# A change to a kernel

A Trainium2 kernel in Tile. Each change is traced through the code before it is run; then its result is given, and at the end why.

## The inputs

From the reference program:

~~~python
D_MODEL = 2048
BATCH = 1
SEQ = 512
DEPTH = 1
N_MIXERS = 4
D_FF = 4 * D_MODEL
NORM_EPS = 1e-6
FNET_GROUPS = 8
FNET_GC = D_MODEL // FNET_GROUPS
CONV_WIDTH = 31
GRID_W = 64
NA_HEADS = 16
NA_HEAD_DIM = D_MODEL // NA_HEADS
NA_WIN_H = 8
NA_WIN_W = 16
NA_QCOLS = 16
NA_KBAND = 2 * NA_WIN_W
S5_GC = 16
S5_GROUPS = D_MODEL // S5_GC
S5_STATE = 64
kernel_name = "hybrid_fnet_conformer_natten_s5_encoder"
~~~

The reference program's inputs, by name, type and shape:

~~~text
x: float32 [1, 512, 2048]
mix_norm: float32 [1, 2048]
fnet_w: float32 [1, 2048, 2048]
fnet_b: float32 [1, 2048]
conv_w_in: float32 [0, 2048, 4096]
conv_b_in: float32 [0, 4096]
conv_w_dw: float32 [0, 31, 2048]
conv_b_dw: float32 [0, 2048]
conv_ln_g: float32 [0, 2048]
conv_ln_b: float32 [0, 2048]
conv_w_out: float32 [0, 2048, 2048]
conv_b_out: float32 [0, 2048]
na_w_qkv: float32 [0, 2048, 6144]
na_q_gain: float32 [0, 128]
na_k_gain: float32 [0, 128]
na_rpb: float32 [0, 16, 15, 31]
na_w_o: float32 [0, 2048, 2048]
s5_w_in: float32 [0, 2048, 2048]
s5_a_re: float32 [0, 2, 128, 64]
s5_a_im: float32 [0, 2, 128, 64]
s5_log_dt: float32 [0, 2, 128]
s5_b_re: float32 [0, 2, 128, 64, 16]
s5_b_im: float32 [0, 2, 128, 64, 16]
s5_c_re: float32 [0, 2, 128, 16, 64]
s5_c_im: float32 [0, 2, 128, 16, 64]
s5_d: float32 [0, 128, 16]
s5_w_glu: float32 [0, 2048, 4096]
mlp_norm: float32 [1, 2048]
mlp_w1: float32 [1, 2048, 8192]
mlp_w2: float32 [1, 8192, 2048]
~~~

## The kernel

This version passes the check below.

~~~python
from contextlib import ExitStack
import numpy as np
import concourse.bass as bass
import concourse.tile as tile
from concourse import mybir
from concourse._compat import with_exitstack
F32 = mybir.dt.float32
F32R = mybir.dt.float32r
AF = mybir.ActivationFunctionType
ALU = mybir.AluOpType
P = 128
S = 512
D = 2048
DFF = 8192
G = 8
GC = D // G
EPS = 1e-6
NP = 258
NQ = 256
NT = P + 2 + P
NF = D // P
NE = 8
ZR = 40
AHEAD = 2
WARM = 10
WL0_AFTER = 11
FOLDS = (4, 5, 6, 7)
LOWS = (9, 9)
START = "zxc"
ADDED = (0, 1, 2)
SUM_AT = 5
HIGH0 = (6, 7)
SPLIT_WX = 11
X_COLS = 3
X_SPLIT = 5
HIGH1 = 2
LOW1 = (3, 3)
RAW_V = (0, 2, 4)
ORDERED = (mybir.EngineType.PE, mybir.EngineType.Activation, mybir.EngineType.DVE, mybir.EngineType.Pool)
NU = 64
BLK = 7 * 256
T1, T3, T2, T4, B11, B21, B22, B12 = range(8)
PRODUCTS = (("P1", 0, 0, B11), ("P2", 0, 1, B21), ("P4", 0, 2, T4), ("P6", 1, 2, T2), ("P7", 1, 0, T3), ("P5", 1, 1, T1), ("P3", 1, 3, B22))
ORTHO = 1.0 / float(np.sqrt(S * GC))
_A = np.arange(128)
_B = np.r_[128, 255:128:-1]
_GROUPS = np.arange(G)[:, None] * GC
_COLS = (_GROUPS[:, :, None] + np.stack([_A, _B])[None]).ravel()
_HALF = np.arange(128)
_FIRST = np.r_[_HALF, 128, 256 - _HALF[1:]]
_ORDER = np.r_[_FIRST, S - _FIRST[1:], 256]
_C1 = [("cc", P + 1), ("ss", P - 1)]
_C2 = [("tab", 4 * NT), ("zq", 1), ("sx", 1)]
_C3 = [("ex", G * P)]
def _offsets(parts):
    off, at = {}, 0
    for name, n in parts:
        off[name] = at
        at += n
    return off, at
def _constants():
    c = np.arange(P)
    odd = (c % 2).astype(np.float64)
    cc = np.cos(2 * np.pi * ((c[:, None] * c[None, :]) % GC) / GC)
    cc[0] = 1 - odd
    cc[:, 0] = 1 - odd
    ss = np.sin(2 * np.pi * ((c[:, None] * c[None, :]) % GC) / GC)
    c1 = [cc, odd[:, None], ss[:, 1:]]
    kp = np.r_[_HALF, 128, 0]
    kq = np.r_[128, _HALF[1:]]
    tabs = []
    for t in range(4):
        n = _ORDER.reshape(2, P, 2)[t // 2, :, t % 2, None]
        tabs += [np.cos(2 * np.pi * ((n * kp) % S) / S) * ORTHO, np.sin(2 * np.pi * ((n * kq) % S) / S) * ORTHO]
    zq = np.ones((P, 1))
    zq[0] = 0.0
    sx = np.where((np.arange(P)[:, None] % 16) < G, 1.0, -1.0)
    c2 = [*tabs, zq, sx]
    ex = np.zeros((P, G, P))
    for g in range(G):
        ex[g, g] = odd
        ex[32 + g, g] = odd
    c3 = [ex.reshape(P, G * P)]
    return [np.concatenate(v, 1).astype(np.float32) for v in ([np.eye(P)], c1, c2, c3)]
@with_exitstack
def fnet_mlp_kernel(ctx: ExitStack, tc, xt, xz, g2t, bt, wl, wx, w1, w2, c0, c1, c2, c3, act_d, out):
    nc = tc.nc
    small = ctx.enter_context(tc.tile_pool(name="small", bufs=1))
    wraw = ctx.enter_context(tc.tile_pool(name="wraw", bufs=2))
    wspl = ctx.enter_context(tc.tile_pool(name="wspl", bufs=2))
    tmp = ctx.enter_context(tc.tile_pool(name="tmp", bufs=1))
    mix = ctx.enter_context(tc.tile_pool(name="mix", bufs=2))
    ps = ctx.enter_context(tc.tile_pool(name="ps", bufs=8, space=bass.MemoryType.PSUM))
    keep = ctx.enter_context(tc.tile_pool(name="keep", bufs=1))
    def f32(t):
        return t.bitcast(F32)
    def bank():
        return ps.tile([P, 512], F32, name="ps")
    def load_w(src):
        raw = wraw.tile([P, D], F32, name="raw", tag="raw")
        nc.sync.dma_start(out=raw, in_=src)
        return raw
    def w_tiles():
        hi = wspl.tile([P, D], F32R, name="w_hi", tag="w_hi")
        lo = wspl.tile([P, D], F32R, name="w_lo", tag="w_lo")
        return hi, lo
    def split_w(raw, hi=None, lo=None):
        if hi is None:
            hi, lo = w_tiles()
        nc.scalar.copy(out=hi, in_=raw)
        nc.vector.tensor_tensor(out=lo, in0=raw, in1=f32(hi), op=ALU.subtract)
        return hi, lo
    def mm3(out_ps, l_hi, l_lo, r_hi, r_lo, start, stop):
        nc.tensor.matmul(out_ps, l_hi, r_hi, start=start, stop=False)
        nc.tensor.matmul(out_ps, l_hi, r_lo, start=False, stop=False)
        nc.tensor.matmul(out_ps, l_lo, r_hi, start=False, stop=stop)
    def rsqrt(v, r, y, t):
        nc.scalar.activation(out=t, in_=v, func=AF.Sqrt)
        nc.vector.reciprocal(out=y, in_=t)
        nc.vector.tensor_tensor(out=t, in0=y, in1=y, op=ALU.mult)
        nc.vector.tensor_tensor(out=t, in0=t, in1=v, op=ALU.mult)
        nc.vector.tensor_scalar(out=t, in0=t, scalar1=-0.5, scalar2=1.5, op0=ALU.mult, op1=ALU.add)
        nc.vector.tensor_tensor(out=r, in0=y, in1=t, op=ALU.mult)
        return r
    def in_program_order(first):
        info = mybir.DependencyInfo(mybir.DependencyClass.NoSync, mybir.DependencyReason.DATA)
        ahead = {}
        for ins in nc.cur_bb.bb.instructions[first:]:
            if ins.engine in ORDERED:
                if ins.engine in ahead:
                    tc.add_manual_dep(ins, ahead[ins.engine], info, reason="program order")
                ahead[ins.engine] = ins.name
    start = len(nc.cur_bb.bb.instructions)
    warm = small.tile([P, 1], F32, name="warm")
    nc.vector.memset(warm, 1.0)
    nc.scalar.activation(out=warm, in_=warm, func=AF.Sqrt)
    all_ones = small.tile([P, P], F32, name="all_ones")
    nc.vector.memset(all_ones, 1.0)
    idle_ps = bank()
    for _ in range(WARM):
        nc.tensor.matmul(idle_ps[:, :P], all_ones, all_ones, start=True, stop=True)
    sums = tmp.tile([P, D], F32, name="sums")
    c0_sb = small.tile([P, P + NF], F32, name="c0_sb")
    g2_sb = small.tile([P, NF], F32, name="g2_sb")
    b_sb = small.tile([P, NF], F32, name="b_sb")
    blk_a = ctx.enter_context(tc.tile_pool(name="blk_a", bufs=3, side="right"))
    def columns(n):
        t = blk_a.tile([P, 3602], F32R, name="cols", tag="blk_a")
        at = 0
        def take(w):
            nonlocal at
            at += w
            return t[:, at - w:at]
        return take
    take = [columns(i) for i in range(3)]
    p_hi = [take[0](NP) for g in range(G)]
    p_lo = [take[1](NP) for g in range(G)]
    qs = [take[g // 5](NQ) for g in range(15)] + [take[2](NQ)]
    q_hi, q_lo = qs[:G], qs[G:]
    xs = take[0](NP)
    wxs = take[2](D)
    ph = tc.alloc_tile_pool(name="ph", bufs=1, side="right")
    ph2 = tc.alloc_tile_pool(name="ph2", bufs=2, side="right")
    o1, n1 = _offsets(_C1)
    o2, n2 = _offsets(_C2)
    o3, n3 = _offsets(_C3)
    ident, g1_sb = c0_sb[:, :P], c0_sb[:, P:]
    c1_sb = ph.tile([P, n1], F32, name="c1_sb")
    c2_sb = ph.tile([P, n2], F32, name="c2_sb")
    ex_r = ph.tile([P, G * P], F32R, name="ex_r")
    x3 = [keep.tile([P, 3, S], F32, name="x3", tag="x3", bufs=5) for _ in range(5)]
    x1 = [x3[f // 3][:, f % 3] for f in range(NF - 1)] + [keep.tile([P, S], F32, name="x15", tag="x15")]
    xz_sb = ph.tile([P, 2 * S + 2], F32, name="xz_sb")
    z8 = ph.tile([P, S], F32R, name="z8")
    wx_raw = ph.tile([P, 256], F32, name="wx_raw")
    wx_hi = ph.tile([P, 256], F32R, name="wx_hi")
    wx_lo = ph.tile([P, 256], F32R, name="wx_lo")
    early_raw = []
    nc.sync.dma_start(out=c0_sb, in_=c0)
    nc.scalar.dma_start(out=x1[1], in_=xt[P:2 * P, :])
    for what in START:
        if what == "x":
            nc.sync.dma_start(out=x1[0], in_=xt[0:P, :])
        elif what == "z":
            nc.scalar.dma_start(out=xz_sb[0:ZR], in_=xz)
        elif what == "c":
            nc.sync.dma_start(out=c1_sb, in_=c1)
    for f in range(2, NF):
        nc.sync.dma_start(out=x1[f], in_=xt[f * P:(f + 1) * P, :])
        if f == WL0_AFTER:
            early_raw.append(load_w(wl[0]))
    nc.vector.memset(f32(ex_r), 0.0)
    nc.vector.memset(f32(z8), 0.0)
    nc.gpsimd.memset(f32(wxs), 0.0)
    nc.gpsimd.dma_start(out=ex_r[0:ZR], in_=c3[0:ZR, o3["ex"]:o3["ex"] + G * P])
    for t in [*p_hi, *p_lo, xs]:
        nc.gpsimd.memset(f32(t)[:, 257:NP], 0.0)
    nc.sync.dma_start(out=c2_sb, in_=c2)
    nc.sync.dma_start(out=wx_raw, in_=wx.rearrange("r (b c) -> (r b) c", b=8))
    early_raw.append(load_w(wl[1]))
    ccx = c1_sb[:, o1["cc"]:o1["cc"] + P + 1]
    ssx = c1_sb[:, o1["ss"]:o1["ss"] + P - 1]
    tab = c2_sb[:, o2["tab"]:o2["tab"] + 4 * NT]
    zq = c2_sb[:, o2["zq"]:o2["zq"] + 1]
    sx = c2_sb[:, o2["sx"]:o2["sx"] + 1]
    def chunk(v, t):
        return v.rearrange("p (h k q) -> p h q k", h=2, q=2)[:, t // 2, t % 2]
    H = D // 2
    raw = ph.tile([P, G, 4, 256], F32, name="raw")
    ms = ph.tile([P, 4, G], F32, name="ms")
    ones = ph.tile([P, 2], F32, name="ones")
    nc.vector.memset(ones, 1.0)
    nc.vector.memset(ms, 0.0)
    quads = [wspl.tile([P, D], F32, name=f"sq{i}", tag=("w_hi", "w_lo")[i]) for i in range(2)]
    added = [quads[i // 4][:, i % 4 * S:(i % 4 + 1) * S] for i in range(8)]
    def add_squares(g):
        if g in ADDED:
            i = 2 * ADDED.index(g)
            for k in (0, 1):
                if i + k:
                    nc.vector.tensor_tensor(out=added[0], in0=added[0], in1=added[i + k], op=ALU.add)
    def square_sums():
        vp = bank()[:, :8]
        for t in range(4):
            nc.tensor.matmul(vp[:, 2 * t:2 * t + 2], chunk(added[0], t), ones, start=True, stop=True)
        nc.vector.tensor_copy(out=ms[:, :, ADDED[0]], in_=vp.rearrange("p (t k) -> p t k", k=2)[:, :, 0])
    def transposes(g):
        if g in ADDED:
            return None
        tp = [bank(), bank()]
        for i in range(2):
            for t in range(4):
                o = (t % 2) * 256 + i * P
                nc.tensor.transpose(out=tp[t // 2][:, o:o + P], in_=chunk(x1[2 * g + i], t), identity=ident)
        return tp
    def squares(g, tp):
        if g in ADDED:
            i = 2 * ADDED.index(g)
            for k in (0, 1):
                nc.scalar.activation(out=added[i + k], in_=x1[2 * g + k], func=AF.Square)
            return
        for t in range(4):
            v = tp[t // 2][:, t % 2 * 256:t % 2 * 256 + 256]
            nc.scalar.activation(out=v, in_=v, func=AF.Square, accum_out=ms[:, t, g:g + 1])
    def fold_channels(g):
        xa, xb = x1[2 * g], x1[2 * g + 1]
        s = ph2.tile([P, S], F32, name="s", tag="s")
        ee = ph2.tile([P, S], F32, name="ee")
        oo = ph2.tile([P, S], F32, name="oo")
        ga = g1_sb[:, 2 * g:2 * g + 1]
        nc.scalar.mul(out=s, in_=xb, mul=g1_sb[:, 2 * g + 1:2 * g + 2])
        nc.vector.scalar_tensor_tensor(out=oo, in0=xa, scalar=ga, in1=s, op0=ALU.mult, op1=ALU.subtract)
        zeros = zero_rows() if g == 0 else iter([])
        next(zeros, None)
        nc.vector.scalar_tensor_tensor(out=ee, in0=xa, scalar=ga, in1=s, op0=ALU.mult, op1=ALU.add)
        next(zeros, None)
        return ee, oo
    def zero_rows():
        z0, z1 = xz_sb[0:ZR, 0:S], xz_sb[0:ZR, S:2 * S]
        nc.scalar.mul(out=z1, in_=z1, mul=xz_sb[0:ZR, 2 * S + 1:2 * S + 2])
        nc.vector.scalar_tensor_tensor(
            out=z0, in0=z0, scalar=xz_sb[0:ZR, 2 * S:2 * S + 1], in1=z1, op0=ALU.mult, op1=ALU.subtract
        )
        yield
        nc.scalar.copy(out=z8[0:ZR], in_=z0)
        nc.vector.tensor_tensor(out=z8[32:ZR], in0=z0[32:ZR], in1=f32(z8)[32:ZR], op=ALU.subtract)
        yield
    def channel_dft(g, ee, oo):
        banks = [bank(), bank()]
        for t in range(4):
            o = (t % 2) * 256 + P + 1
            nc.tensor.matmul(banks[t // 2][:, o:o + P - 1], chunk(oo, t), ssx, start=True, stop=True)
        yield
        for t in range(4):
            o = (t % 2) * 256
            pb = banks[t // 2]
            nc.tensor.matmul(pb[:, o:o + P + 1], chunk(ee, t), ccx, start=True, stop=False)
            nc.tensor.matmul(pb[:, o:o + P], chunk(z8, t), ex_r[:, g * P:(g + 1) * P], start=False, stop=True)
        yield banks
    def keep_raw(g, banks):
        for h in range(2):
            copy = nc.vector.tensor_copy if h == 0 and g in RAW_V else nc.scalar.copy
            copy(out=raw[:, g, 2 * h:2 * h + 2], in_=banks[h].rearrange("p (t k) -> p t k", t=2))
    def split_wx():
        nc.scalar.copy(out=wx_hi, in_=wx_raw)
        nc.vector.tensor_tensor(out=wx_lo, in0=wx_raw, in1=f32(wx_hi), op=ALU.subtract)
        for o, part in ((0, wx_hi), (32, wx_hi), (64, wx_lo)):
            nc.gpsimd.dma_start(out=wxs[o:o + 2 * G].rearrange("r (b c) -> r b c", b=8), in_=part)
    def scale_tables():
        mv = ph.tile([P, 4], F32, name="mv")
        nc.vector.reduce_sum(out=mv, in_=ms, axis=mybir.AxisListType.X)
        nc.vector.tensor_scalar(out=mv, in0=mv, scalar1=1.0 / D, scalar2=EPS, op0=ALU.mult, op1=ALU.add)
        r1 = rsqrt(mv, *(ph.tile([P, 4], F32, name=f"{v}1") for v in ("r", "y", "t")))
        for t in (1, 0, 2, 3):
            ts = tab[:, t * NT:(t + 1) * NT]
            if t % 3:
                nc.vector.tensor_scalar(out=ts, in0=ts, scalar1=r1[:, t:t + 1], scalar2=None, op0=ALU.mult)
            else:
                nc.scalar.mul(out=ts, in_=ts, mul=r1[:, t:t + 1])
    def parity_products(lhs, lo, width):
        bk = bank()
        outs = bk[:, 0:width], bk[:, width:2 * width]
        for odd in (1, 0):
            for t in (odd, 3 - odd):
                nc.tensor.matmul(outs[odd], lhs(t), tab[:, t * NT + lo:t * NT + lo + width], start=t < 2, stop=t >= 2)
        return outs
    def cos_columns(even, odd, tag="ee"):
        full = ph2.tile([P, NP], F32, name="full", tag=tag)
        nc.vector.tensor_tensor(out=full[:, 0:P], in0=even[:, 0:P], in1=odd[:, 0:P], op=ALU.add)
        nc.vector.tensor_tensor(out=full[:, P + 1:256], in0=even[:, 1:P], in1=odd[:, 1:P], op=ALU.subtract)
        nc.vector.tensor_tensor(
            out=full[:, P:257:P], in0=even[:, P:P + 2], in1=odd[:, P:P + 2], op=ALU.subtract
        )
        return full[:, :257]
    def sin_columns(even, odd):
        full = ph2.tile([P, NP], F32, name="full", tag="oo")
        nc.vector.tensor_tensor(out=full[:, 0:P], in0=odd, in1=even, op=ALU.add)
        nc.vector.tensor_tensor(out=full[:, P:256], in0=odd, in1=even, op=ALU.subtract)
        return full[:, :256]
    def odd_columns(odd_ps):
        odd = ph2.tile([P, P + 2], F32, name="odd", tag="odd", bufs=4)[:, :odd_ps.shape[1]]
        nc.scalar.copy(out=odd, in_=odd_ps)
        return odd
    def position_dft(g):
        cp = parity_products(lambda t: raw[:, g, t, 0:P], 0, P + 2)
        sp = parity_products(lambda t: raw[:, g, t, P:], P + 2, P)
        return cp, sp
    def position_columns(cp, sp):
        c_odd, s_odd = odd_columns(cp[1]), odd_columns(sp[1])
        return cos_columns(cp[0], c_odd), sin_columns(sp[0], s_odd)
    def position_split(g, fp, fq):
        nc.scalar.copy(out=p_hi[g][:, :257], in_=fp)
        nc.scalar.mul(out=q_hi[g], in_=fq, mul=zq)
        nc.vector.tensor_tensor(out=p_lo[g][:, :257], in0=fp, in1=f32(p_hi[g])[:, :257], op=ALU.subtract)
        nc.vector.scalar_tensor_tensor(out=q_lo[g], in0=fq, scalar=zq, in1=f32(q_hi[g]), op0=ALU.mult, op1=ALU.subtract)
    def fold_parts(raw_w, n):
        fw = sums[:, n % 2 * H:(n % 2 + 1) * H]
        nc.vector.tensor_tensor(out=fw, in0=raw_w[:, :H], in1=raw_w[:, H:], op=ALU.add)
        yield
        nc.vector.tensor_tensor(out=raw_w[:, :H], in0=raw_w[:, :H], in1=raw_w[:, H:], op=ALU.subtract)
        yield fw, raw_w[:, :H]
    def fold(f):
        if f < NF:
            return list(fold_parts(load_w(wl[f]), f))[1]
        return None
    def split_high(hi, src, parts=(0, 1)):
        w = src[0].shape[1]
        for i in parts:
            nc.scalar.copy(out=hi[:, i * w:(i + 1) * w], in_=src[i])
    def split_low(src, hi, lo, i):
        w = src[0].shape[1]
        cs = slice(i * w, (i + 1) * w)
        nc.vector.tensor_tensor(out=lo[:, cs], in0=src[i], in1=f32(hi[:, cs]), op=ALU.subtract)
    channels = {}
    pending = {}
    folded = {}
    w_split = {}
    folds = [fold_parts(v, n) for n, v in enumerate(early_raw)]
    def fold_step(i):
        v = next(folds[i // 2])
        if i % 2:
            folded[i // 2] = v
    def fillers(g):
        if g == SPLIT_WX:
            split_wx()
        for i in range(4):
            if g == FOLDS[i]:
                fold_step(i)
        if g == HIGH0[0]:
            w_split[0] = w_tiles()
        for i in range(2):
            if g == HIGH0[i]:
                split_high(w_split[0][0], folded[0], (i,))
        for i in range(2):
            if g == LOWS[i]:
                split_low(folded[0], *w_split[0], i)
    channels[0] = fold_channels(0)
    tps = {0: transposes(0)}
    dft0 = channel_dft(0, *channels.pop(0))
    next(dft0)
    tps[1] = transposes(1)
    for g in range(G):
        if g and g + 1 < G:
            tps[g + 1] = transposes(g + 1)
        if g + 1 < G:
            channels[g + 1] = fold_channels(g + 1)
        squares(g, tps.pop(g))
        if g == G - 1:
            scale_tables()
        if g >= AHEAD:
            keep_raw(g - AHEAD, pending.pop(g - AHEAD))
        add_squares(g)
        if g == SUM_AT and ADDED:
            square_sums()
        *_, pending[g] = dft0 if g == 0 else channel_dft(g, *channels.pop(g))
        fillers(g)
    fillers(8)
    for g in sorted(pending)[:-1]:
        keep_raw(g, pending.pop(g))
    fillers(9)
    banks_f = (bank(), bank())
    def linear_p(f, gs, mp):
        hi, lo = w_split[f]
        for g in gs:
            cs = slice(g * P, (g + 1) * P)
            mm3(mp[:, :NP], hi[:, cs], lo[:, cs], p_hi[g], p_lo[g], g == 0, False)
    def linear_x(f, mp):
        nc.tensor.matmul(mp[:, :NP], wxs[:, f * P:(f + 1) * P], xs, start=False, stop=True)
    def linear_q(f, gs, mq):
        hi, lo = w_split[f]
        for g in gs:
            cs = slice(H + g * P, H + (g + 1) * P)
            mm3(mq[:, :NQ], hi[:, cs], lo[:, cs], q_hi[g], q_lo[g], g == 0, g == G - 1)
    mp, mq = banks_f
    xcol = ph.tile([P, 4, 16, G], F32, name="xcol")
    src = raw[:, :, :, P].rearrange("p g t -> p t g").unsqueeze(2)
    pend = {g: position_dft(g) for g in range(2)}
    cols = {}
    for g in range(G + 1):
        if g < G:
            cols[g] = position_columns(*pend.pop(g))
        if g == 0:
            keep_raw(G - 1, pending.pop(G - 1))
            nc.vector.tensor_copy(out=xcol, in_=src.broadcast_to([P, 4, 16, G]))
        fillers(g + 10)
        if g == HIGH1:
            w_split[1] = w_tiles()
            split_high(w_split[1][0], folded[1], (0,))
        if g == HIGH1 + 1:
            split_high(w_split[1][0], folded[1], (1,))
        for i in range(2):
            if g == LOW1[i]:
                split_low(folded[1], *w_split[1], i)
        if g:
            position_split(g - 1, *cols.pop(g - 1))
        if g == X_COLS:
            full = cos_columns(even, odd_columns(odd), "s")
        if g == X_SPLIT:
            nc.scalar.mul(out=xs[:, :257], in_=full, mul=sx)
            nc.vector.scalar_tensor_tensor(
                out=xs[32:64, :257], in0=full[32:64], scalar=sx[32:64], in1=f32(xs)[32:64, :257], op0=ALU.mult, op1=ALU.subtract
            )
        if g + 2 < G:
            pend[g + 2] = position_dft(g + 2)
        if g == 0:
            even, odd = parity_products(lambda t: xcol[:, t].rearrange("p a b -> p (a b)"), 0, P + 2)
        if g:
            linear_p(0, [g - 1], mp)
            linear_q(0, [g - 1], mq)
        if g == G:
            linear_x(0, mp)
    nc.sync.dma_start(out=g2_sb, in_=g2t)
    nc.sync.dma_start(out=b_sb, in_=bt)
    ph2.release()
    ph.release()
    blk_b = ctx.enter_context(tc.tile_pool(name="blk_b", bufs=5, side="right"))
    def block(i):
        return (blk_a if i % 8 < 3 else blk_b).tile(
            [P, 2 * BLK], F32R, name="blk", tag="blk_a" if i % 8 < 3 else "blk_b"
        )
    total = bank()
    half = [None] * 9
    pairs = [None] * 8
    def squares_at(f):
        return half[min(f // 2, 6)][:, 2 * (f % 2):2 * (f % 2) + 2]
    def half_scaled(f):
        if f % 2 == 0:
            half[f // 2] = mix.tile([P, 8, 256], F32, name="halves", tag="mix")
        to = half[f // 2][:, B11:B12 + 1:B12 - B11] if f % 2 == 0 else half[f // 2][:, B21:B22 + 1]
        nc.scalar.mul(out=to, in_=x1[f].rearrange("p (t k) -> p t k", t=2), mul=g2_sb[:, f:f + 1])
    def square(f):
        nc.scalar.activation(out=squares_at(f), in_=x1[f].rearrange("p (t k) -> p t k", t=2), func=AF.Square)
    def add_square(f):
        nc.tensor.matmul(total, all_ones, squares_at(f), start=f == 0, stop=f == NF - 1)
    def sub(out, a, b):
        return nc.vector.tensor_tensor(out=out, in0=a, in1=b, op=ALU.subtract)
    def add(out, a, b):
        return nc.vector.tensor_tensor(out=out, in0=a, in1=b, op=ALU.add)
    def combine(t, made):
        w = t.shape[2]
        sub(made[:, T1:T3 + 1], t[:, B12].unsqueeze(1).broadcast_to([P, 2, w]), t[:, B11:B22 + 1:2])
        sub(made[:, T2], t[:, B11], made[:, T3])
        sub(made[:, T4], t[:, B21], made[:, T2])
    def make_pair(i):
        t = half[i]
        combine(t, t)
        pairs[i] = block(i + 3)
        hi, lo = (pairs[i][:, k * BLK:(k + 1) * BLK] for k in range(2))
        src = t[:, :B12].rearrange("p s k -> p (s k)")
        nc.scalar.copy(out=hi, in_=src)
        sub(lo, src, f32(hi))
    def evacuate(f, mp, mq):
        bf = b_sb[:, f:f + 1]
        xx = x1[f]
        both = bass.AP(tensor=mp.tensor, offset=mp.offset, ap=[mp.ap[0], (1, 2), (1, 256)])
        xv = xx.rearrange("p (t k) -> p t k", t=2)
        yield nc.vector.scalar_tensor_tensor(out=xv, in0=both, scalar=bf, in1=xv, op0=ALU.add, op1=ALU.add)
        yield nc.vector.tensor_tensor(out=xx[:, 1:256], in0=xx[:, 1:256], in1=mq[:, 1:256], op=ALU.subtract)
        yield nc.vector.tensor_tensor(out=xx[:, 256:511], in0=xx[:, 256:511], in1=mq[:, 1:256], op=ALU.add)
    raws = {}
    quads_of = {}
    def load_unit(n):
        if n < NU:
            raws[n] = load_w(w1[n])
    def prepare(n):
        if n >= NU:
            return
        r = raws.pop(n).rearrange("p (s k) -> p s k", s=4)
        c = sums.rearrange("p (s k) -> p s k", s=4)
        hi = [keep.tile([P, 3, S], F32R, name="a_hi", tag="x3", bufs=5), wspl.tile([P, 4, S], F32R, name="b_hi", tag="w_hi")]
        lo = [keep.tile([P, 3, S], F32R, name="a_lo", tag="x3", bufs=5), wspl.tile([P, 4, S], F32R, name="b_lo", tag="w_lo")]
        nc.scalar.copy(out=hi[0], in_=r[:, :3])
        sub(c[:, 0], r[:, 3], r[:, 0])
        add(c[:, 2], c[:, 0], r[:, 2])
        add(c[:, 1], r[:, 3], r[:, 2])
        sub(c[:, 3], r[:, 1], c[:, 2])
        yield
        nc.scalar.copy(out=hi[1], in_=c)
        sub(lo[0], r[:, :3], f32(hi[0]))
        sub(lo[1], c, f32(hi[1]))
        quads_of[n] = hi, lo
        yield
    def multiply(n, banks):
        hi, lo = quads_of.pop(n)
        u = n % 4
        for name, part, slot, mov in PRODUCTS:
            if u == 0:
                banks[name] = bank()
            for v in range(2):
                out_ps = banks[name][:, v * 256:(v + 1) * 256]
                for k in range(2):
                    cs = slice((2 * k + v) * P, (2 * k + v + 1) * P)
                    w_hi, w_lo = hi[part][:, slot, cs], lo[part][:, slot, cs]
                    b = pairs[2 * u + k]
                    m_hi, m_lo = b[:, mov * 256:(mov + 1) * 256], b[:, BLK + mov * 256:BLK + (mov + 1) * 256]
                    first, end = u == 0 and k == 0, u == 3 and k == 1
                    for i, (w, m) in enumerate(((w_hi, m_hi), (w_hi, m_lo), (w_lo, m_hi))):
                        nc.tensor.matmul(
                            out_ps, w, m, start=first and v == 0 and i == 0, stop=end and v == 1 and i == 2, skip_group_check=True
                        )
    def first_copy(banks, act):
        nc.scalar.copy(out=act[:, 0], in_=banks["P1"])
    def gather(banks, act):
        c11, c21, c22, c12 = (act[:, i] for i in range(4))
        add(c12, banks["P6"], c11)
        add(c11, banks["P2"], c11)
        add(c22, banks["P7"], c12)
        add(c21, banks["P4"], c22)
        add(c12, banks["P5"], c12)
        add(c22, banks["P5"], c22)
        add(c12, banks["P3"], c12)
    def activate(p, act, r2):
        for h in range(2):
            v = act[:, 2 * h:2 * h + 2].rearrange("p s (t k) -> p (s t) k", t=2)
            rr = r2[:, h * 256:(h + 1) * 256].unsqueeze(1).broadcast_to([P, 4, 256])
            nc.vector.scalar_tensor_tensor(out=v, in0=v, scalar=0.0, in1=rr, op0=ALU.max, op1=ALU.mult)
        nc.scalar.activation(out=act, in_=act, func=AF.Square)
        nc.scalar.dma_start(out=act_d[p].rearrange("p (s k) -> p s k", s=4), in_=act)
    folded[2] = fold(2)
    for f in range(NF):
        if f:
            mp, mq = bank(), bank()
            gs = range(G)
            linear_p(f, gs, mp)
            linear_x(f, mp)
            linear_q(f, gs, mq)
            add_square(f - 1)
        n = f + 2
        if n < NF:
            w_split[n] = w_tiles()
            split_high(w_split[n][0], folded[n])
        if f == NF - 1:
            unit = prepare(0)
            next(unit)
            next(unit)
        ev = evacuate(f, mp, mq)
        for i in range(2):
            next(ev)
            if n < NF:
                split_low(folded[n], *w_split[n], i)
        for _ in ev:
            pass
        if f < 14:
            half_scaled(f)
        square(f)
        nc.sync.dma_start(out=out[f * P:(f + 1) * P, :], in_=x1[f])
        if f + 3 < NF:
            folded[f + 3] = fold(f + 3)
        if f % 2 == 0 and 2 <= f < 12:
            make_pair(f // 2 - 1)
        if f == NF - 3:
            load_unit(0)
            load_unit(1)
    add_square(NF - 1)
    load_unit(2)
    def norm_scale():
        yt = mix.tile([P, 4, S], F32, name="yt", tag="mix")
        nc.vector.tensor_scalar(out=yt[:, 3], in0=total, scalar1=1.0 / D, scalar2=EPS, op0=ALU.mult, op1=ALU.add)
        return rsqrt(yt[:, 3], keep.tile([P, S], F32, name="r2", tag="x15"), yt[:, 1], yt[:, 2])
    loaded = {}
    ready = {}
    def load_act(p, t=None):
        if p < 16:
            loaded[p] = mix.tile([P, 4, S], F32, name="a_raw", tag="mix") if t is None else t
            nc.scalar.dma_start(out=loaded[p], in_=act_d[p].rearrange("p (s k) -> p s k", s=4))
    def split_act(p):
        if p >= 16:
            return
        src = loaded.pop(p)
        hi, lo = (block(2 * p + k + 3)[:, :4 * S].rearrange("p (s k) -> p s k", s=4) for k in range(2))
        nc.scalar.copy(out=hi, in_=src)
        sub(lo, src, f32(hi))
        ready[p] = hi, lo
    def positions(t, k):
        v = k % 2 * 256
        return t[:, 0:4:3, v:v + 256] if k < 2 else t[:, 1:3, v:v + 256]
    split2 = {}
    NG = 64
    def load2(m):
        if m < NG:
            raws[m] = load_w(w2[m])
    def prepare2(m):
        if m < NG:
            split2[m] = split_w(raws.pop(m))
    banks, act = {}, None
    done = None
    for n in range(NU):
        p, u = divmod(n, 4)
        if n:
            load_unit(n + 2)
        if n == NU - 2:
            load2(0)
        if n == NU - 1:
            load2(1)
            load_act(0, mix.tile([P, 4, S], F32, name="a_raw", tag="mix"))
            load_act(1, sums.rearrange("p (s k) -> p s k", s=4))
        unit = prepare(n + 1)
        next(unit, None)
        multiply(n, banks)
        if u == 3:
            act = mix.tile([P, 4, S], F32, name="act", tag="mix")
            first_copy(banks, act)
        next(unit, None)
        if n == 0:
            make_pair(5)
            half_scaled(14)
            half_scaled(15)
        if n == 1:
            make_pair(6)
            make_pair(7)
        if n == 2:
            r2 = norm_scale()
        if n == NU - 1:
            prepare2(0)
            split_act(0)
            split_act(1)
        if u == 0 and done:
            activate(*done, r2)
            done = None
        if u == 3:
            gather(banks, act)
            done = p, act
    activate(*done, r2)
    for m in range(NG):
        e, dp = divmod(m, 8)
        load2(m + 2)
        if dp in (0, 2):
            load_act(2 * e + 2 + dp // 2)
        prepare2(m + 1)
        if dp in (4, 6):
            split_act(2 * e + 2 + dp // 2 - 2)
        hi, lo = split2.pop(m)
        yp = [bank(), bank()]
        last = m == NG - 1
        order = [(k, u) for u in range(2) for k in range(8)] if last else [(k, u) for k in range(8) for u in range(2)]
        for k, u in order:
            cs = slice(k * 256 + u * P, k * 256 + (u + 1) * P)
            a_hi, a_lo = (positions(t, k % 4) for t in ready[2 * e + k // 4])
            mm3(yp[u], hi[:, cs], lo[:, cs], a_hi, a_lo, k == 0, k == 7)
        ys = keep.tile([P, 3, S], F32, name="ys", tag="x3", bufs=5)
        for u in range(2):
            nc.scalar.copy(out=ys[:, u], in_=yp[u])
            if last:
                nc.gpsimd.dma_start(out=out[(2 * dp + u) * P:(2 * dp + u + 1) * P, :], in_=ys[:, u], accum_op=ALU.add)
        if not last:
            to = out[2 * dp * P:(2 * dp + 2) * P, :].rearrange("(u p) s -> p u s", p=P)
            nc.gpsimd.dma_start(out=to, in_=ys[:, :2], accum_op=ALU.add)
    in_program_order(start)
def _quads(w):
    q = w.reshape(4, 2, 2, P, 16, 2, 2, P).transpose(4, 0, 3, 5, 2, 1, 6, 7)
    q = np.stack([q[:, :, :, 0, 0], q[:, :, :, 0, 1], q[:, :, :, 1, 1], q[:, :, :, 1, 0]], 3)
    return q.reshape(NU, P, D)
def kernel(**inputs):
    import concourse.bacc as bacc
    from concourse.bass_utils import run_bass_kernel_spmd
    x = np.asarray(inputs["x"])[0]
    wf = np.asarray(inputs["fnet_w"])[0][:, _COLS]
    w1 = np.asarray(inputs["mlp_w1"])[0][_COLS]
    w2 = np.asarray(inputs["mlp_w2"])[0][:, _COLS]
    g1 = np.asarray(inputs["mix_norm"])[0]
    xt = x.T[:, _ORDER]
    wf4 = wf.reshape(G, GC, NF, P)
    c0, c1, c2, c3 = _constants()
    xz = np.zeros((ZR, 2 * S + 2), x.dtype)
    for o in (0, 32):
        xz[o:o + G] = np.concatenate([xt[0::GC], xt[128::GC], g1[0::GC, None], g1[128::GC, None]], 1)
    arrays = {
        "xt": xt[_COLS],
        "xz": xz,
        "g2t": np.asarray(inputs["mlp_norm"])[0][_COLS].reshape(NF, P).T,
        "bt": np.asarray(inputs["fnet_b"])[0][_COLS].reshape(NF, P).T,
        "wl": np.stack([wf4[:, _A], wf4[:, _B]]).transpose(3, 2, 0, 1, 4).reshape(NF, P, D),
        "wx": np.concatenate([wf[0::GC], wf[128::GC]]),
        "w1": _quads(w1),
        "w2": w2.reshape(NE, 8, P, 8, 256).transpose(0, 3, 2, 1, 4).reshape(NE * 8, P, D),
        "c0": np.concatenate([c0, g1[_COLS].reshape(NF, P).T], 1),
        "c1": c1,
        "c2": c2,
        "c3": c3,
    }
    arrays = {f"in_{k}": np.ascontiguousarray(v) for k, v in arrays.items()}
    nc = bacc.Bacc("TRN2", target_bir_lowering=False, num_devices=1, dynamic_dma_scratch_size=4096)
    args = [
        nc.dram_tensor(k, v.shape, mybir.dt.from_np(v.dtype), kind="ExternalInput").ap()
        for k, v in arrays.items()
    ]
    args.append(nc.dram_tensor("act_d", (16, P, D), F32).ap())
    args.append(nc.dram_tensor("out_0", (D, S), F32, kind="ExternalOutput").ap())
    with tile.TileContext(nc) as tc:
        fnet_mlp_kernel(tc, *args)
    res = run_bass_kernel_spmd(nc, [arrays], core_ids=[0]).results[0]["out_0"]
    full = np.empty((S, D), np.float32)
    full[np.ix_(_ORDER, _COLS)] = res.T
    return full[None]
~~~

## The check

Each version is built for the chip and then run in the instruction-level simulator with its race detector on. The run must end, and the outputs must be finite and agree with the reference within bounds. A version can fail by a data race, a semaphore race, a deadlock, NaN or inf, wrong values, a read of memory that it has not written, or a refusal by the build. The simulator fills memory that was never written with NaN and refuses most reads of bytes that still belong to an earlier tile. Tile gives a tile its slot at its first write; tiles of one tag take their slots in the order in which the code first writes them, while other ready work may be reordered; a deadlock over slots is found when the kernel is built.

## Change 1, to the kernel above

~~~diff
--- before.py
+++ after.py
@@ -39,7 +39,7 @@
 ORDERED = (mybir.EngineType.PE, mybir.EngineType.Activation, mybir.EngineType.DVE, mybir.EngineType.Pool)
 NU = 64
 BLK = 7 * 256
-T1, T3, T2, T4, B11, B21, B22, B12 = range(8)
+T1, T3, B11, T4, T2, B21, B22, B12 = range(8)
 PRODUCTS = (("P1", 0, 0, B11), ("P2", 0, 1, B21), ("P4", 0, 2, T4), ("P6", 1, 2, T2), ("P7", 1, 0, T3), ("P5", 1, 1, T1), ("P3", 1, 3, B22))
 ORTHO = 1.0 / float(np.sqrt(S * GC))
 _A = np.arange(128)
@@ -459,36 +459,48 @@
             [P, 2 * BLK], F32R, name="blk", tag="blk_a" if i % 8 < 3 else "blk_b"
         )
     total = bank()
-    half = [None] * 9
     pairs = [None] * 8
-    def squares_at(f):
-        return half[min(f // 2, 6)][:, 2 * (f % 2):2 * (f % 2) + 2]
-    def half_scaled(f):
+    sq = [None] * NF
+    def square(f):
+        if f % 4 == 0:
+            tile4 = mix.tile([P, 4, S], F32, name="sq", tag="mix")
+            sq[f:f + 4] = [tile4[:, i] for i in range(4)]
+        nc.scalar.activation(out=sq[f], in_=x1[f], func=AF.Square)
+    def add_square(f):
+        for t in range(4):
+            nc.tensor.matmul(
+                total[:, 2 * t:2 * t + 2], sq[f][:, t * P:(t + 1) * P], all_ones[:, :2],
+                start=f == 0 and t == 0, stop=f == NF - 1 and t == 3, skip_group_check=True,
+            )
+    def split_pos(f):
         if f % 2 == 0:
-            half[f // 2] = mix.tile([P, 8, 256], F32, name="halves", tag="mix")
-        to = half[f // 2][:, B11:B12 + 1:B12 - B11] if f % 2 == 0 else half[f // 2][:, B21:B22 + 1]
-        nc.scalar.mul(out=to, in_=x1[f].rearrange("p (t k) -> p t k", t=2), mul=g2_sb[:, f:f + 1])
-    def square(f):
-        nc.scalar.activation(out=squares_at(f), in_=x1[f].rearrange("p (t k) -> p t k", t=2), func=AF.Square)
-    def add_square(f):
-        nc.tensor.matmul(total, all_ones, squares_at(f), start=f == 0, stop=f == NF - 1)
+            pairs[f // 2] = block(f // 2 + 3)
+        o = (B21 if f % 2 else B11) * 256
+        hi, lo = (pairs[f // 2][:, k * BLK + o:k * BLK + o + S] for k in range(2))
+        nc.scalar.mul(out=hi, in_=x1[f], mul=g2_sb[:, f:f + 1])
+        yield
+        nc.vector.scalar_tensor_tensor(out=lo, in0=x1[f], scalar=g2_sb[:, f:f + 1], in1=f32(hi), op0=ALU.mult, op1=ALU.subtract)
+        yield
     def sub(out, a, b):
         return nc.vector.tensor_tensor(out=out, in0=a, in1=b, op=ALU.subtract)
     def add(out, a, b):
         return nc.vector.tensor_tensor(out=out, in0=a, in1=b, op=ALU.add)
-    def combine(t, made):
-        w = t.shape[2]
-        sub(made[:, T1:T3 + 1], t[:, B12].unsqueeze(1).broadcast_to([P, 2, w]), t[:, B11:B22 + 1:2])
-        sub(made[:, T2], t[:, B11], made[:, T3])
-        sub(made[:, T4], t[:, B21], made[:, T2])
+    def combined(t):
+        return t[:, :6].rearrange("p (a b) k -> p a (b k)", a=2)[:, :, :S]
     def make_pair(i):
-        t = half[i]
-        combine(t, t)
-        pairs[i] = block(i + 3)
-        hi, lo = (pairs[i][:, k * BLK:(k + 1) * BLK] for k in range(2))
-        src = t[:, :B12].rearrange("p s k -> p (s k)")
-        nc.scalar.copy(out=hi, in_=src)
-        sub(lo, src, f32(hi))
+        t = mix.tile([P, 8, 256], F32, name="halves", tag="mix")
+        for f in (2 * i, 2 * i + 1):
+            to = t[:, B21:B22 + 1] if f % 2 else t[:, B11:B12 + 1:B12 - B11]
+            nc.scalar.mul(out=to, in_=x1[f].rearrange("p (t k) -> p t k", t=2), mul=g2_sb[:, f:f + 1])
+        sub(t[:, T1:T3 + 1], t[:, B12].unsqueeze(1).broadcast_to([P, 2, 256]), t[:, B11:B22 + 1:B22 - B11])
+        sub(t[:, T2], t[:, B11], t[:, T3])
+        sub(t[:, T4], t[:, B21], t[:, T2])
+        hi, lo = (combined(pairs[i][:, k * BLK:(k + 1) * BLK].rearrange("p (s k) -> p s k", k=256)) for k in range(2))
+        yield
+        nc.scalar.copy(out=hi, in_=combined(t))
+        yield
+        sub(lo, combined(t), f32(hi))
+        yield
     def evacuate(f, mp, mq):
         bf = b_sb[:, f:f + 1]
         xx = x1[f]
@@ -505,6 +517,9 @@
     def prepare(n):
         if n >= NU:
             return
+        if n < 4:
+            quads_of[n] = split_w(raws.pop(n))
+            return
         r = raws.pop(n).rearrange("p (s k) -> p s k", s=4)
         c = sums.rearrange("p (s k) -> p s k", s=4)
         hi = [keep.tile([P, 3, S], F32R, name="a_hi", tag="x3", bufs=5), wspl.tile([P, 4, S], F32R, name="b_hi", tag="w_hi")]
@@ -520,6 +535,21 @@
         sub(lo[1], c, f32(hi[1]))
         quads_of[n] = hi, lo
         yield
+    def multiply_plain(n, banks):
+        hi, lo = quads_of.pop(n)
+        for i, parts in enumerate(((0, 1), (3, 2))):
+            for v in range(2):
+                if n == 0:
+                    banks[i, v] = bank()
+                for k in range(2):
+                    for j, part in enumerate(parts):
+                        o = part * S + (2 * k + v) * P
+                        b = pairs[2 * n + k]
+                        at = (B21 if j else B11) * 256
+                        mm3(
+                            banks[i, v], hi[:, o:o + P], lo[:, o:o + P], b[:, at:at + S], b[:, BLK + at:BLK + at + S],
+                            n == 0 and k == 0 and j == 0, n == 3 and k == 1 and j == 1,
+                        )
     def multiply(n, banks):
         hi, lo = quads_of.pop(n)
         u = n % 4
@@ -549,8 +579,15 @@
         add(c12, banks["P5"], c12)
         add(c22, banks["P5"], c22)
         add(c12, banks["P3"], c12)
+    def gather_plain(banks, act, r2):
+        for i in range(2):
+            for v in range(2):
+                o = v * 256
+                to = act[:, 1:3, o:o + 256] if i else act[:, 0:4:3, o:o + 256]
+                two = [t.rearrange("p (t k) -> p t k", t=2) for t in (banks[i, v], r2)]
+                nc.vector.scalar_tensor_tensor(out=to, in0=two[0], scalar=0.0, in1=two[1], op0=ALU.max, op1=ALU.mult)
     def activate(p, act, r2):
-        for h in range(2):
+        for h in range(2 if p else 0):
             v = act[:, 2 * h:2 * h + 2].rearrange("p s (t k) -> p (s t) k", t=2)
             rr = r2[:, h * 256:(h + 1) * 256].unsqueeze(1).broadcast_to([P, 4, 256])
             nc.vector.scalar_tensor_tensor(out=v, in0=v, scalar=0.0, in1=rr, op0=ALU.max, op1=ALU.mult)
@@ -564,15 +601,14 @@
             linear_p(f, gs, mp)
             linear_x(f, mp)
             linear_q(f, gs, mq)
-            add_square(f - 1)
+        if f > 1:
+            add_square(f - 2)
         n = f + 2
         if n < NF:
             w_split[n] = w_tiles()
             split_high(w_split[n][0], folded[n])
         if f == NF - 1:
-            unit = prepare(0)
-            next(unit)
-            next(unit)
+            list(prepare(0))
         ev = evacuate(f, mp, mq)
         for i in range(2):
             next(ev)
@@ -580,23 +616,35 @@
                 split_low(folded[n], *w_split[n], i)
         for _ in ev:
             pass
-        if f < 14:
-            half_scaled(f)
+        pos = split_pos(f) if f < 10 else iter([])
+        next(pos, None)
         square(f)
         nc.sync.dma_start(out=out[f * P:(f + 1) * P, :], in_=x1[f])
         if f + 3 < NF:
             folded[f + 3] = fold(f + 3)
-        if f % 2 == 0 and 2 <= f < 12:
-            make_pair(f // 2 - 1)
+        next(pos, None)
         if f == NF - 3:
             load_unit(0)
             load_unit(1)
+    add_square(NF - 2)
     add_square(NF - 1)
     load_unit(2)
     def norm_scale():
-        yt = mix.tile([P, 4, S], F32, name="yt", tag="mix")
-        nc.vector.tensor_scalar(out=yt[:, 3], in0=total, scalar1=1.0 / D, scalar2=EPS, op0=ALU.mult, op1=ALU.add)
-        return rsqrt(yt[:, 3], keep.tile([P, S], F32, name="r2", tag="x15"), yt[:, 1], yt[:, 2])
+        v, r, y, t = (small.tile([P, 4], F32, name=f"n{i}") for i in range(4))
+        nc.vector.tensor_scalar(
+            out=v, in0=total[:, 0:8:2], scalar1=1.0 / D, scalar2=EPS, op0=ALU.mult, op1=ALU.add
+        )
+        rsqrt(v, r, y, t)
+        wide = sums[:, :S]
+        nc.scalar.copy(out=wide.rearrange("p (t k) -> p t k", t=4), in_=r.unsqueeze(2).broadcast_to([P, 4, P]))
+        yield
+        across = bank()
+        for i in range(4):
+            cs = slice(i * P, (i + 1) * P)
+            nc.tensor.matmul(across[:, cs], wide[:, cs], ident, start=True, stop=True)
+        r2 = keep.tile([P, S], F32, name="r2")
+        nc.scalar.copy(out=r2, in_=across)
+        yield r2
     loaded = {}
     ready = {}
     def load_act(p, t=None):
@@ -624,6 +672,7 @@
             split2[m] = split_w(raws.pop(m))
     banks, act = {}, None
     done = None
+    norm = norm_scale()
     for n in range(NU):
         p, u = divmod(n, 4)
         if n:
@@ -636,20 +685,24 @@
             load_act(1, sums.rearrange("p (s k) -> p s k", s=4))
         unit = prepare(n + 1)
         next(unit, None)
-        multiply(n, banks)
-        if u == 3:
+        if p:
+            multiply(n, banks)
+        else:
+            multiply_plain(n, banks)
+        if p and u == 3:
             act = mix.tile([P, 4, S], F32, name="act", tag="mix")
             first_copy(banks, act)
         next(unit, None)
+        if n < 2:
+            for f in ((10, 11), (12, 13, 14, 15))[n]:
+                list(split_pos(f))
         if n == 0:
-            make_pair(5)
-            half_scaled(14)
-            half_scaled(15)
+            next(norm)
         if n == 1:
-            make_pair(6)
-            make_pair(7)
-        if n == 2:
-            r2 = norm_scale()
+            r2 = next(norm)
+        if not p:
+            for _ in zip(make_pair(2 * n), make_pair(2 * n + 1)):
+                pass
         if n == NU - 1:
             prepare2(0)
             split_act(0)
@@ -658,7 +711,11 @@
             activate(*done, r2)
             done = None
         if u == 3:
-            gather(banks, act)
+            if p:
+                gather(banks, act)
+            else:
+                act = mix.tile([P, 4, S], F32, name="act", tag="mix")
+                gather_plain(banks, act, r2)
             done = p, act
     activate(*done, r2)
     for m in range(NG):
~~~

### Trace

1. Hunks in order.
 - Slot constants become T1=0, T3=1, B11=2, T4=3, T2=4, B21=5, B22=6, B12=7.
 - `half`, `squares_at`, `half_scaled` and `combine` go. `sq`, `split_pos`, `combined` and a generator `make_pair` come; tags `mix` and `blk_*`.
 - `add_square` now writes columns 0..7 of `total`.
 - `prepare` for n<4 uses `split_w`. `multiply_plain` takes four banks, `gather_plain` evacuates them, and `activate` skips its max for p=0.
 - The f loop lags `add_square` by two. `norm_scale` becomes a generator using `small` n0..n3, `sums`, a bank, and a new `keep` tag `r2`.
 - The n loop runs the plain path for n=0..3.

2. Slots. `B11:B12+1:B12-B11` is 2:8:5, giving 2 and 7. `B11:B22+1:B22-B11` gives 2 and 6, so T1=B12-B11 and T3=B12-B22, as before. T2=B11-T3 and T4=B21-T2 are unchanged. `combined` takes `t[:, :6]` as 2×3 slots and the first 512 of each: slots 0,1 (T1,T3) and 3,4 (T4,T2). `split_pos` writes slots 2,3 (even f) and 5,6 (odd f), ending at 1280+512=1792=BLK. After `make_pair`, slots 0..6 are all written, and slot 3 has changed from B12 to T4. `PRODUCTS` never names B12.

3. Is slot 3 overwritten before the plain product reads B12? At n, `multiply_plain(n, banks)` reads pairs 2n and 2n+1, and only afterwards does `zip(make_pair(2 * n), make_pair(2 * n + 1))` write them. Tile tracks that write-after-read between PE and ACT/DVE. The zip ends when the first generator stops; the second has by then run through its third yield, so its `sub(lo, ...)` exists.

4. Who writes the pairs before use? f=0..9 write pairs 0..4 (`block(3..7)`, five `blk_b` slots). n=0 writes pair 5 and n=1 writes pairs 6 and 7 (`block(8..10)`, three `blk_a` slots, free after the f=15 matmuls). n=2 reads 4,5 and n=3 reads 6,7. All are ready.

5. Weights. `_quads` stacks (d,c) = (0,0),(0,1),(1,1),(1,0), each [k, v, P]. For d=0 the parts by c are 0,1; for d=1 they are 3,2. The code has `((0, 1), (3, 2))`, with offset `part * S + (2 * k + v) * P`. Row f=4n+2k+c matches `pairs[2 * n + k]`, with B11 for c=0 and B21 for c=1. Each bank has one start (n=0,k=0,j=0) and one stop (n=3,k=1,j=1), filling 512 columns. No second start clears its bits.

6. `gather_plain`: i=0 writes `act[:, 0:4:3]`, slots 0 and 3 (C11, C12); i=1 writes slots 1,2 (C21, C22). The two position halves come from `t`, and shapes are [P,2,256] on all three operands. One tensor input is in PSUM and the other in SBUF, which the Trainium skill's PSUM page permits (at most one from PSUM). `activate` at p=0 then only squares: max and r2 were already applied.

7. `total`. f=0,t=0 starts and clears the bank's bits; t=1..3 of f=0 find clear bits and overwrite, later f accumulate. That is the single-`first_mm` idiom on disjoint columns. f=2..15 add 0..13, then 14 and 15 follow. Output row j, column 2t is the sum for position tP+j. The read `total[:, 0:8:2]` is [P,4], all written.

8. `norm_scale`. `wide[p, tP+k]=r[p,t]`; the matmul with `ident` gives across[k, tP+j]=r[j,t], the needed broadcast. Four starts in one bank clear bits, not data, and nothing accumulates there. `sums` last served `folded[15]`, read at f=13, and `prepare(4)` writes it only at n=3. The first `next` comes at n=0, and the second returns r2 at n=1, before n=3 uses it.

9. `mix`, two slots, in first-write order: sq 0-3, 4-7, 8-11, 12-15, then eight halves, then `act`. sq 8-11 needs sq 0-3 free: `add_square(3)` comes at f=5. sq 12-15 needs `add_square(7)`, at f=9. Halves 0 needs `add_square(11)` (f=13), halves 1 needs `add_square(15)`, after the loop. Halves 2 waits for `sub(lo...)` of pair 0, emitted at n=0. `act` at n=3 follows pair 6's last read. Every releaser stands earlier than its waiter, so `in_program_order` closes no cycle.

10. `x3` and `x15`. `prepare(4)` at n=3 is the first to take `x3` slots: tile f=0..2 was last read by `make_pair(1)` at n=0, tile f=3..5 by `make_pair(2)` at n=1. Tile f=12..14 is read at n=3 and reused only by `prepare(6)` at n=5. x15 lives until n=3, and r2 no longer shares its slot.

11. `wraw`, `wspl`. `list(prepare(0))` at f=15 takes the slots of `w_split[14]`; `prepare(1)` takes those of 15, whose matmuls are already emitted. `raws` 0 and 1 are loaded at f=13, 2 after the loop, 3 at n=1, 4 at n=2 before `prepare(4)`.

12. PSUM banks: mp, mq and `total` in the f loop. Then four plain plus `total`, later `across`: at most six with f=15's leftovers aside. At n=4 seven banks are wanted; `gather_plain` at n=3 frees the four, and `total` and `across` are already read. Eight slots suffice.

13. Space, bytes per partition with 32-byte padding. small 32+512+576+64+64+4·32=1376; wraw 16384; wspl 32768; sums 8192; mix 16384; keep 30720+2048+2048=34816. Left sum: 109920. blk_a 3·14432=43296; blk_b 5·14336=71680. Total 224896. Against 229376 less the 4096 scratch set by the kernel, 225280 remain, so at most 384 are spare. The earlier phase has ph 53632 plus ph2 14464 = 68096 in place of 71680, which is smaller. Tight, but the printed numbers fit; any small extra reservation of the builder is not visible.

14. Legality. F32R operands are written by ACT or DVE with F32R output, as elsewhere. The broadcast `r.unsqueeze(2)` is an ordinary step-0 read. `add_square` uses fp32 stationary 128 columns and moving 2, like `square_sums`. For n≥4 `multiply` reads pairs all completed by n=3; its slots 2, 5 and 6 keep the `split_pos` values, which equal scaled x split hi/lo.

15. Weighing: no value, order or slot fault was found. The riskiest new access is the in-place replacement of slot 3 after the plain product, closed by `multiply_plain(n, banks)` preceding `make_pair` and by Tile's tracking. The remaining risk is the margin of at most 384 bytes. The forecast is a pass.

Verdict before the run: it passes the check (chance of passing: 85 in 100).

### Result

The version passed the check. It also gave the right result on a Trainium2 chip.

## Why change 1 passed

A near version deadlocked:

~~~text
DeadlockException: Deadlock detected!
Tile blk_1490 (needed by I-1491, InstActivation from kernel.py::480) is waiting for a slot of tag 'blk_a' of pool 'blk_a' (bufs=3); all of that tag's slots are held by cols_100, cols_101, cols_99.
Tile raw_1640 (needed by I-1641, InstDMACopy from kernel.py::101) is waiting for a slot of tag 'raw' (without tag= or offset=, a tile's tag is its name) of pool 'wraw' (bufs=2); all of that tag's slots are held by raw_1494, raw_1566.
If the tiles on a line above must be live at the same time, raise bufs= for their tag or give some of them another tag.
  line 783, in kernel: with tile.TileContext(nc) as tc:
~~~

From that version to this one:

~~~diff
--- before.py
+++ after.py
@@ -617,11 +617,11 @@
         for _ in ev:
             pass
-        pos = split_pos(f)
-        next(pos)
+        pos = split_pos(f) if f < 10 else iter([])
+        next(pos, None)
         square(f)
         nc.sync.dma_start(out=out[f * P:(f + 1) * P, :], in_=x1[f])
         if f + 3 < NF:
             folded[f + 3] = fold(f + 3)
-        next(pos)
+        next(pos, None)
         if f == NF - 3:
             load_unit(0)
@@ -694,4 +694,7 @@
             first_copy(banks, act)
         next(unit, None)
+        if n < 2:
+            for f in ((10, 11), (12, 13, 14, 15))[n]:
+                list(split_pos(f))
         if n == 0:
             next(norm)
~~~

The easiest place to break is the first write of pairs 5 to 7. `block(f // 2 + 3)` at f=10 is `block(8)`, tag `blk_a`, whose three slots belong to the `cols` tiles. `linear_p`, `linear_x` and `linear_q` read those tiles until f=15.

In the near version `split_pos(f)` ran at every f. Its `nc.scalar.mul(out=hi, ...)` at f=10 is likely the message's I-1491, an InstActivation waiting for `blk_a` while cols_99, cols_100 and cols_101 hold all three slots. `in_program_order` keeps later ACT work behind it, including `split_high(w_split[n][0], folded[n])` for n=13 at f=11. The f=13 matmuls then never get weights, so the `cols` tiles are never released. The `raw` line follows from this: raw_1494 and raw_1566 are likely `fold(13)` and `fold(14)`, whose splits are stuck, and raw_1640 is `fold(15)`.

`split_pos(f) if f < 10 else iter([])` keeps the loop within the five `blk_b` slots, `block(3)` to `block(7)`. The loop over `((10, 11), (12, 13, 14, 15))[n]` takes `blk_a` only after the f=15 matmuls are issued. Pair 5 is still ready before n=2 and pairs 6 and 7 before n=3. The rule, that a slot waiter must not stand before its releasers on an in-order queue, comes from the code and the message.

The trace in hindsight. The forecast was right. Step 4 decided it: pairs 0 to 4 fill `blk_b`, and `block(8..10)` come after the f=15 matmuls, before n=2 and n=3 read them. The last step instead called the replacement of slot 3 the riskiest access; the near run shows the tighter constraint was the `blk_a` takeover that step 4 had closed. Recounted: 109920 + 43296 + 71680 = 224896 bytes, which leaves 384 below 225280. Step 13 left open an unseen builder reservation; the successful build settles that it fits. The chip result also agrees with the value, bank and normalisation reasoning of steps 5 to 8.

To carry over. When a change moves a tile's first write earlier in a kernel that pins each engine to program order, find which tiles hold its tag's slots and check that no work needed to release them stands behind that write on its engine.
